# A change to a kernel

A Trainium2 kernel in Tile. Each change is traced through the code before it is run; then its result is given, and at the end why.

## The inputs

From the reference program:

~~~python
D_MODEL = 1024
BATCH = 1
SEQ = 1024
DEPTH = 1
DEC_BATCH = 1
DEC_SEQ = 64
PAST_LEN = 256
CHUNK = 64
SB_HEADS = 16
SB_HEAD_DIM = 64
SB_WIDTH = SB_HEADS * SB_HEAD_DIM
CONV_CH = D_MODEL
CONV_WIDTH = 31
MEM_TOKENS = 256
MEM_HEADS = 4
MEM_HEAD_DIM = D_MODEL // MEM_HEADS
MEM_WIDTH = MEM_HEADS * MEM_HEAD_DIM
N_BRANCH = 3
FFN_DIM = 2816
FFN_CONV_WIDTH = 3
Q_BLOCK = 128
NORM_EPS = 1e-6
IN_WIDTH = 3 * SB_WIDTH + 2 * CONV_CH + MEM_WIDTH + N_BRANCH * D_MODEL
kernel_name = 'stickbreak_conformer_memory_streaming_encoder'
_drawn_inputs = setup_inputs
def setup_inputs(seed: int = 0) -> dict:
    key = jax.random.key(seed)
    ks = iter(jax.random.split(key, 40))
    def nrm(shape, scale=1.0):
        return jax.random.normal(next(ks), shape, jnp.float32) * scale
    def gain(shape):
        return 1.0 + nrm(shape, 0.02)
    L = DEPTH
    return {
        'x_prompt': nrm((BATCH, SEQ, D_MODEL)),
        'x_sample': nrm((DEC_BATCH, DEC_SEQ, D_MODEL)),
        'mem_prompt': nrm((BATCH, MEM_TOKENS, D_MODEL)),
        'cache_sb_k': nrm((L, DEC_BATCH, SB_HEADS, PAST_LEN, SB_HEAD_DIM)),
        'cache_sb_v': nrm((L, DEC_BATCH, SB_HEADS, PAST_LEN, SB_HEAD_DIM)),
        'state_conv': nrm((L, DEC_BATCH, CONV_WIDTH - 1, CONV_CH), 0.5),
        'state_ffn_conv': nrm((L, DEC_BATCH, FFN_CONV_WIDTH - 1, 2 * FFN_DIM)),
        'cache_mem_k': nrm((L, DEC_BATCH, MEM_HEADS, MEM_TOKENS, MEM_HEAD_DIM)),
        'cache_mem_v': nrm((L, DEC_BATCH, MEM_HEADS, MEM_TOKENS, MEM_HEAD_DIM)),
        'g_mem': gain((L, D_MODEL)),
        'w_mem_kv': nrm((L, D_MODEL, 2 * MEM_WIDTH), D_MODEL ** -0.5),
        'g_mix_pre': gain((L, D_MODEL)),
        'g_mix_post': gain((L, D_MODEL)),
        'w_in': nrm((L, D_MODEL, IN_WIDTH), D_MODEL ** -0.5),
        'w_sb_o': nrm((L, SB_WIDTH, D_MODEL), SB_WIDTH ** -0.5),
        'conv_dw_w': nrm((L, CONV_WIDTH, CONV_CH), CONV_WIDTH ** -0.5),
        'conv_dw_b': nrm((L, CONV_CH), 0.02),
        'conv_ln_g': gain((L, CONV_CH)),
        'conv_ln_b': nrm((L, CONV_CH), 0.02),
        'w_conv_o': nrm((L, CONV_CH, D_MODEL), CONV_CH ** -0.5),
        'w_mem_o': nrm((L, MEM_WIDTH, D_MODEL), MEM_WIDTH ** -0.5),
        'w_out': nrm((L, D_MODEL, D_MODEL), D_MODEL ** -0.5),
        'g_ffn_pre': gain((L, D_MODEL)),
        'g_ffn_post': gain((L, D_MODEL)),
        'w_ffn_up': nrm((L, D_MODEL, 2 * FFN_DIM), D_MODEL ** -0.5),
        'ffn_dw_w': nrm((L, FFN_CONV_WIDTH, 2 * FFN_DIM), FFN_CONV_WIDTH ** -0.5),
        'w_ffn_down': nrm((L, FFN_DIM, D_MODEL), FFN_DIM ** -0.5),
    }
def setup_inputs(seed=0):
    import zlib
    import numpy as np
    out = dict(_drawn_inputs(seed))
    spreads = {}
    factors = {'g_mem': 8.071,
     'g_mix_post': 3.441,
     'conv_ln_g': 4.233,
     'conv_ln_b': 5.188,
     'g_ffn_pre': 2.871,
     'g_ffn_post': 17.99,
     'cache_sb_k': 3.071}
    for name, (base, spread) in spreads.items():
        noise = np.random.default_rng([zlib.crc32(name.encode()), seed]).standard_normal(out[name].shape)
        drawn = base * np.exp(spread * noise) if base else spread * noise
        out[name] = __import__('jax').numpy.asarray(drawn.astype(out[name].dtype))
    for name, factor in factors.items():
        out[name] = (out[name] * factor).astype(out[name].dtype)
    return out
~~~

## The kernel

This version passes the check below. Parts that the changes do not touch are left out, as marked.

~~~python
from contextlib import ExitStack
import concourse.bass as bass
import concourse.tile as tile
from concourse import mybir
from concourse.masks import make_identity, make_upper_triangular
from concourse._compat import with_exitstack
F32 = mybir.dt.float32
F32R = mybir.dt.float32r
BF16 = mybir.dt.bfloat16
AF = mybir.ActivationFunctionType
ALU = mybir.AluOpType
AX = mybir.AxisListType
PSUM = bass.MemoryType.PSUM
DRAM = bass.MemoryType.DRAM
P = 128
D = 1024
NK = D // P
TP = 1024
TS = 64
T = TP + TS
# ... lines 21 to 27 left out
NO = TP + 2 + TS
HW = 4 * 274
CH = ((0, 364), (364, 362), (726, 362))
# ... lines 31 to 44 left out
def encoder_step(ctx: ExitStack, tc: tile.TileContext, I, O):
    nc = tc.nc
    ACT, DVE, POOL, PE, SP = nc.scalar, nc.vector, nc.gpsimd, nc.tensor, nc.sync
    cp = ctx.enter_context(tc.tile_pool(name="cp", bufs=1))
    held = ctx.enter_context(ExitStack())
    wp = held.enter_context(tc.tile_pool(name="wp", bufs=2, reuse_waits="tile"))
    hp = held.enter_context(tc.tile_pool(name="hp", bufs=NK, reuse_waits="tile"))
    banks = ctx.enter_context(ExitStack())
    pp = banks.enter_context(tc.tile_pool(name="pp", bufs=2, space=PSUM))
    dp = ctx.enter_context(tc.tile_pool(name="dp", bufs=1, space=DRAM))
# ... lines 55 to 64 left out
    mean = cp.tile([P, P], F32, name="mean")
    POOL.memset(mean, 1.0 / D)
# ... lines 67 to 81 left out
    def split(hi, lo, src):
        ACT.copy(out=hi, in_=src)
        DVE.tensor_tensor(out=lo, in0=src, in1=hi.bitcast(F32), op=ALU.subtract)
    def split_scaled(hi, lo, src, col):
        ACT.activation(hi, src, AF.Copy, scale=col)
        DVE.scalar_tensor_tensor(
            out=lo, in0=src, scalar=col, in1=hi.bitcast(F32), op0=ALU.mult, op1=ALU.subtract
# ... lines 89 to 91 left out
    units = [(nm, i) for i in range(NK) for nm in ("cb", "ca", "qm", "ga", "gb")] + [("gc", i) for i in range(NK)]
    base = {"cb": CB, "ca": CA, "qm": CM, "ga": GA, "gb": GB, "gc": GC}
# ... lines 94 to 104 left out
            r = wp.tile([P, NK, P], F32, tag="wraw", name=f"wraw{i}", bufs=3)
# ... lines 106 to 114 left out
            hi = wp.tile([P, NK, P], F32R, tag="whi", name=f"whi{i}")
# ... lines 116 to 118 left out
    def next_w(ahead=2):
# ... lines 120 to 127 left out
        raws.pop(i, None)
        return ready.pop(i)
# ... lines 130 to 135 left out
    def dense_steps(r, chunks, evac, name, kouter=False, ahead=2, tags=("mm",) * 3, lag=0):
        w = next_w(ahead)
        if kouter:
            ps = [bank(tags[i], f"{name}_{i}") for i in range(len(chunks))]
            order = [(k + lag * (ci == 2), ci, k) for k in range(NK) for ci in range(len(chunks))]
            for _, ci, k in sorted(order):
                t0, n = chunks[ci]
                mms(ps[ci][:, :n], w, r, k, (slice(None), slice(t0, t0 + n)), k == 0, k == NK - 1)
                if k == NK - 1:
                    evac(ps[ci][:, :n], t0, n)
                yield k == NK - 1
            return
        for ci, (t0, n) in enumerate(chunks):
            ps = bank(tags[ci], f"{name}_{ci}")
            for k in range(NK):
                mms(ps[:, :n], w, r, k, (slice(None), slice(t0, t0 + n)), k == 0, k == NK - 1)
                if k == NK - 1:
                    evac(ps[:, :n], t0, n)
                yield k == NK - 1
    def dense(*args, **kw):
        for end in dense_steps(*args, **kw):
            if end:
                yield
    def run(g):
        for _ in g:
            pass
    def act_rows(name):
        hi = [hp.tile([P, HW], F32R, tag="ah", name=f"{name}h{k}")[:, :T] for k in range(NK)]
        lo = [hp.tile([P, HW], F32R, tag="al", name=f"{name}l{k}")[:, :T] for k in range(NK)]
        return hi, lo
    def rstd_of(ms, n, pool, name, tag="rstd", bufs=4):
        r = pool.tile([P, 1], F32, tag=tag, name=name, bufs=bufs)
        POOL.tensor_scalar(out=r[:n], in0=ms[:n], scalar1=EPS, scalar2=None, op0=ALU.add)
        POOL.tensor_tensor(out=r[:n], in0=r[:n], in1=mhalf[:n], op=ALU.pow)
        return r
    def segs(t0, n, gap):
        out = []
        if t0 < TP:
            m = min(n, TP - t0)
            out.append((0, m, t0))
        if t0 + n > TP:
            s = max(t0, TP)
            out.append((s - t0, t0 + n - s, s + gap))
        return out
    def layer_norm(t, tile_of):
# ... lines 181 to 190 stand in the diff
        PE.matmul(mu[:, :n], mean, s[:, :n], start=True, stop=True)
# ... lines 192 to 206 stand in the diff
        yield
        rs = bank("z", f"lrs{t}")
        PE.matmul(rs[:, :n], mean[:n, :], dg[:n, :n], start=True, stop=True)
# ... lines 210 to 217 stand in the diff
    with ExitStack() as st:
        ep = st.enter_context(tc.tile_pool(name="ep", bufs=1, reuse_waits="tile"))
        cw = ep.tile([P, 248], F32, name="cw")
        cst = ep.tile([P, NK * 30], F32, name="cst")
        grow = ep.tile([NK, P], F32, tag="cs", name="grow", bufs=2)
        SP.dma_start(out=grow, in_=I["g_mem"][0].rearrange("(r c) -> r c", c=P))
        def token_tile(src, n, name, tag):
            xt = ep.tile([P, D], F32, tag=tag, name=name, bufs={"qm": 4, "sg": 1}.get(tag, 2))
            SP.dma_start(out=xt[:n], in_=src)
            return xt
        def rstd_raw(xt, n, name, tag="rstd", bufs=4):
            junk = ep.tile([P, D], BF16, tag="junk", name=f"junk_{name}", bufs=1)
            ms = ep.tile([P, 1], F32, tag="ms", name=f"ms_{name}", bufs=4)
            ACT.activation(junk[:n], xt[:n], AF.Square, scale=1.0 / 32.0, accum_out=ms[:n])
            return rstd_of(ms, n, ep, f"rstd_{name}", tag, bufs)
        def norm(xt, n, name):
            r = rstd_raw(xt, n, name)
            DVE.tensor_scalar_mul(xt[:n], xt[:n], r[:n, 0:1])
        def turn(tiles, hi, lo, t0, gcol, name):
            n = sum(m for _, m in tiles)
            def piece(k):
                ps = bank("z" if k % 2 else "tr", f"{name}_{k}")
                o = 0
                for xt, m in tiles:
                    PE.transpose(ps[:, o : o + m], xt[:m, k * P : (k + 1) * P], ident[:m, :m])
                    o += m
                split_scaled(hi(k)[:, t0 : t0 + n], lo(k)[:, t0 : t0 + n], ps[:, :n], gcol[:, k : k + 1])
            return [lambda k=k: piece(k) for k in range(NK)]
        def x_tile(t):
            src = I["x_prompt"][0][t * P : (t + 1) * P, :] if t < 8 else I["x_sample"][0]
            return token_tile(src, rows_of(t), f"x{t}", XTAG[t])
        def vec_in(rows, n, c):
            ps = bank("tr", f"vecT{c}")
            PE.transpose(ps[:, :n], rows, ident[:n, :n])
            (DVE.tensor_copy if c == 0 else ACT.copy)(out=vec[:, c : c + n], in_=ps[:, :n])
        XTAG = ("qm",) * 4 + ("gt", "gt", "u", "u", "sg")
        hT = act_rows("h")
        mt = [ep.tile([P, D], F32, tag="ost", name=f"mem{i}", bufs=2) for i in range(2)]
# ... lines 256 to 262 left out
        def vec_rows():
            rows = ep.tile([40, P], F32, tag="cs", name="vrows", bufs=2)
# ... lines 265 to 267 left out
        def x_group(ts):
            return [lambda t=t: norm(xts[t], rows_of(t), f"x{t}") for t in ts] + turn(
                [(xts[t], rows_of(t)) for t in ts], lambda k: hT[0][k], lambda k: hT[1][k], ts[0] * P, g_pre_c, f"xT{ts[0]}"
            )
        def small_inputs():
# ... lines 273 to 276 left out
            rst = ep.tile([30, D], F32, tag="acc", name="rst", bufs=2)
            SP.dma_start(out=rst, in_=I["state_conv"][0, 0])
            rfs = ep.tile([88, P], F32, tag="cs", name="rfs", bufs=2)
# ... lines 280 to 300 left out
        with tc.manual_schedule(engines={mybir.EngineType.Activation}):
# ... lines 302 to 306 left out
        def mem_kv(kv):
            acc = [bank(tag, f"mkv{kv}_{i}") for i, tag in enumerate(("mm", "mm", "mm", "av"))]
            for k in range(NK):
                wh, wl = (w.rearrange("p k c -> p (k c)") for w in next_w())
                for i, ps in enumerate(acc):
# ... lines 312 to 316 left out
                if k < NK - 1:
                    yield
            stage = []
            for a in range(2):
                st = ep.tile([P, D], F32, tag="ost", name=f"mst{kv}{a}", bufs=2)
                ACT.activation(st[:, 0:512], acc[2 * a], AF.Copy, scale=rmem[a][:, 0:1])
                DVE.tensor_scalar_mul(st[:, 512:D], acc[2 * a + 1], rmem[a][:, 0:1])
# ... lines 324 to 329 left out
            yield
# ... lines 331 to 346 left out
        def drain(n):
            owed[0] += n
            while owed[0] >= 1 and bg:
                bg.pop(0)()
                owed[0] -= 1
            owed[0] = min(owed[0], 1.0)
        def conv_ops(i, u):
            acc = ep.tile([P, 1118], F32, tag="acc", name=f"acc{i}", bufs=2)
            def first():
                ACT.activation(acc, u[:, 0:1118], AF.Identity, bias=cb_c[:, i : i + 1], scale=cw[:, i : i + 1])
            def tap(t):
                DVE.scalar_tensor_tensor(
                    out=acc, in0=u[:, t : t + 1118], scalar=cw[:, t * 8 + i : t * 8 + i + 1], in1=acc,
                    op0=ALU.mult, op1=ALU.add,
                )
            def last():
                SP.dma_start(out=d_cc[i * P : (i + 1) * P, 0:TP], in_=acc[:, 0:TP])
                SP.dma_start(out=d_cc[i * P : (i + 1) * P, TP:T], in_=acc[:, 1054:1118])
            return [first] + [lambda t=t: tap(t) for t in range(1, 31)] + [last]
        def conv_state(i, u):
            tp = bank("tr", f"cs{i}")
            PE.transpose(tp[:30, 0:P], u[:, 1024:1054], ident)
            PE.transpose(tp[:30, P : 2 * P], u[:, 1118:1148], ident)
            cs = ep.tile([30, 2 * P], F32, tag="cs", name=f"cso{i}", bufs=2)
            ACT.copy(out=cs, in_=tp[:30, : 2 * P])
            SP.dma_start(out=O["conv_state_prompt"][0, 0][:, i * P : (i + 1) * P], in_=cs[:, 0:P])
            SP.dma_start(out=O["conv_state_sample"][0, 0][:, i * P : (i + 1) * P], in_=cs[:, P : 2 * P])
        def mem_attention(h, qh, ql):
            ost = [ep.tile([P, T], F32, tag="ost", name=f"ost{h}{j}", bufs=2) for j in range(2)]
            kr = ep.tile([P, 2, 256], F32, tag="mst", name=f"ckr{h}", bufs=2)
# ... lines 377 to 379 left out
            ckh = ep.tile([P, 2, 256], F32R, tag="ck", name=f"ckh{h}", bufs=2)
            ckl = ep.tile([P, 2, 256], F32R, tag="ck", name=f"ckl{h}", bufs=2)
# ... lines 382 to 386 left out
            yield
# ... lines 388 to 394 left out
            def softmax(sc, n, m, pt, name):
                mx = ep.tile([P, 2], F32, tag="mx", name=f"mx{name}", bufs=4)
                sm = ep.tile([P, 2], F32, tag="sm", name=f"sm{name}", bufs=4)
                DVE.tensor_reduce(
                    out=mx[:n, :m], in_=sc[:n, : 256 * m].rearrange("p (a b) -> p a b", b=256), op=ALU.max, axis=AX.X
                )
                DVE.tensor_scalar_mul(mx[:n, :m], mx[:n, :m], -1.0 / 16.0)
                for a in range(m):
                    ACT.activation(
                        pt[:n, a, :], sc[:n, a * 256 : (a + 1) * 256], AF.Exp, bias=mx[:n, a : a + 1],
                        scale=1.0 / 16.0, accum_out=sm[:n, a : a + 1],
                    )
                DVE.reciprocal(sm[:n, :m], sm[:n, :m])
                for a in range(m):
                    DVE.tensor_scalar_mul(pt[:n, a, :], pt[:n, a, :], sm[:n, a : a + 1])
            for g in range(2):
                pt = ep.tile([P, 4, 256], F32, tag="b", name=f"mp{h}{g}", bufs=4)
                for b in range(2):
                    sc = bank("z", f"msc{h}{g}{b}")
                    for a in range(2):
                        scores(sc[:, a * 256 : (a + 1) * 256], 4 * g + 2 * b + a, mkh[h], mkl[h])
                    softmax(sc, P, 2, pt[:, 2 * b : 2 * b + 2, :], f"{h}{g}{b}")
                    yield
                yield
                ph = ep.tile([P, 2, 512], F32R, tag="b", name=f"mph{h}{g}", bufs=4)
                pl = ep.tile([P, 2, 512], F32R, tag="b", name=f"mpl{h}{g}", bufs=4)
                for a in range(2):
                    tp = bank("tr", f"mpT{h}{g}{a}")
                    for t in range(4):
                        PE.transpose(tp[:, t * P : (t + 1) * P], pt[:, t, a * P : (a + 1) * P], ident)
                    split(ph[:, a, :], pl[:, a, :], tp)
                yield
                for j in range(2):
                    o = bank("z", f"mo{h}{g}{j}")
                    c = slice(h * 256 + j * P, h * 256 + (j + 1) * P)
                    for a in range(2):
                        PE.matmul(o, mvh[a][:, c], ph[:, a, :], start=a == 0, stop=False)
                        PE.matmul(o, mvh[a][:, c], pl[:, a, :], start=False, stop=False)
                        PE.matmul(o, mvl[a][:, c], ph[:, a, :], start=False, stop=a == 1)
                    ACT.copy(out=ost[j][:, g * 512 : (g + 1) * 512], in_=o)
                yield
            sc = bank("z", f"msc{h}s")
# ... lines 437 to 447 stand in the diff
                    PE.matmul(
                        o[:, j * TS : (j + 1) * TS], vr[:, a, j * P : (j + 1) * P], pf[:, a * TS : (a + 1) * TS],
                        start=a == 0, stop=a == 1,
                    )
            for j in range(2):
                ACT.copy(out=ost[j][:, TP:T], in_=o[:, j * TS : (j + 1) * TS])
                SP.dma_start(out=d_om[(2 * h + j) * P : (2 * h + j + 1) * P, :], in_=ost[j])
            yield
        mem_gens = []
        def step_mem(n=1):
            for _ in range(n):
                while mem_gens:
                    try:
                        next(mem_gens[0])
# ... lines 462 to 473 stand in the diff
        def conv_b(i):
            sg = ep.tile([P, T], F32, tag="sg", name=f"sg{i}", bufs=1)
            u = ep.tile([P, 1148], F32, tag="u", name=f"u{i}", bufs=2)
            us[i] = (sg, u)
            def evac(ps, t0, n):
                ACT.activation(sg[:, t0 : t0 + n], ps, AF.Sigmoid)
            yield from dense(hT, CH, evac, f"cb{i}")
        def conv_a(i):
            sg, u = us[i]
            def evac(ps, t0, n):
                for o, m, c in segs(t0, n, 60):
                    c0 = c + 30 if c < TP else c
                    DVE.tensor_tensor(
                        out=u[:, c0 : c0 + m], in0=ps[:, o : o + m], in1=sg[:, t0 + o : t0 + o + m], op=ALU.mult
                    )
            yield from dense(hT, CH, evac, f"ca{i}")
        def start_conv(i):
            drain(len(bg))
            _, u = us.pop(i)
            POOL.memset(u[:, 0:30], 0.0)
            POOL.tensor_copy(out=u[:, 1054:1084], in_=cst[:, i * 30 : (i + 1) * 30])
            bg.extend(conv_ops(i, u))
            conv_state(i, u)
        def mem_q(i):
            qmh[i] = ep.tile([P, T], F32R, tag="qm", name=f"qmh{i}", bufs=4)
            qml[i] = ep.tile([P, T], F32R, tag="qm", name=f"qml{i}", bufs=4)
            def evac(ps, t0, n):
                split(qmh[i][:, t0 : t0 + n], qml[i][:, t0 : t0 + n], ps)
            yield from dense(hT, CH, evac, f"qm{i}")
        def pace(g, ops):
            for _ in g:
                drain(ops)
                step_mem()
        todo = [None] * 3
        vrows = []
        slab = 0
        for kv in range(2):
            for _ in mem_kv(kv):
                slab += 1
                if slab == 6:
                    rmem += [rstd_raw(mt[i], P, f"mem{i}", "rmem", 2) for i in range(2)]
                if slab < NT:
                    xts.append(x_tile(slab))
                if slab == 1:
                    vrows.append(vec_rows())
                if slab == 2:
                    vec_in(vrows[0], 40, NK)
                if slab in (4, 8, 9):
                    todo += x_group({4: (0, 1, 2, 3), 8: (4, 5, 6, 7), 9: (8,)}[slab])
                if slab == 8:
                    todo += [lambda h=h: key_turn(h) for h in range(4)]
                if slab == 10:
                    todo.append(small_inputs)
                for _ in range(4):
                    if todo and (f := todo.pop(0)):
                        f()
# ... lines 530 to 540 stand in the diff
            elif nm == "ca":
                pace(conv_a(i), 2.2)
                start_conv(i)
            elif nm == "qm":
                pace(mem_q(i), 2.2)
# ... lines 546 to 565 stand in the diff
            step_mem()
        while live:
            g = live.pop(0)
            if next(g, 0) is None:
# ... lines 570 to 577 stand in the diff
        kept = []
        def project(p, S):
            waiting = []
            def free():
                return p < 2 or all(u.over for u in weave.units[p - 2])
            def keep_q():
                if "qd" not in S:
                    for nm in ("qd", "ql"):
                        S[nm] = [ap.tile([P, T], F32R, tag=nm, name=f"{nm}{p}{i}", bufs=4) for i in range(2)]
                for ps, t0, n in waiting:
                    c = slice(t0, t0 + n)
                    split(S["qd"][0][:, c], S["ql"][0][:, c], ps)
                    weave.work((n, n))
                waiting.clear()
            for end in dense_steps(hT, QCH, lambda *a: waiting.append(a), f"q{p}"):
                if waiting and free():
                    keep_q()
                yield end
            if waiting:
                weave.until(free)
                keep_q()
            for q in (S["qd"], S["ql"]):
                for d, s, e in ((1, 64, 64), (1, 0, 64), (0, 64, 0)):
                    SP.dma_start(out=q[d][s : s + 64, :].bitcast(F32), in_=q[0][e : e + 64, :].bitcast(F32))
            vpast = ap.tile([P, 2, P], F32, tag="vpr", name=f"vpr{p}", bufs=2)
            def load_past(dst, src):
                for i in range(2):
                    SP.dma_start(
                        out=dst[:, :, 64 * i : 64 * i + 64], in_=src[0, 0, 2 * p + i].rearrange("(a p) d -> p a d", p=P)
                    )
            load_past(vpast, I["cache_sb_v"])
            S["vpast"] = vpast
            def token_major(ps, t0, n, nm, out_p, out_s, after=None, guard=None):
                weave.until(lambda: len(kept) < 2)
                kept.append((nm, t0))
                f = ap.tile([P, 384], F32, tag="kvf", name=f"{nm}f{p}_{t0}", bufs=2)
                ACT.copy(out=f[:, :n], in_=ps)
                done = weave.work((n, 0))
                def turn():
                    kept.remove((nm, t0))
                    tp = bank("tr", f"{nm}T{p}_{t0}")
# ... lines 619 to 624 left out
                    sg = ap.tile([P, 384], F32, tag="kvs", name=f"{nm}s{p}_{t0}", bufs=2)
                    ACT.copy(out=sg[:, : m * P], in_=tp[:, : m * P])
                    if after:
                        after(tp, m)
                    for i in range(2):
                        SP.dma_start(
                            out=out_p[0, 0, 2 * p + i, t0 : t0 + m * P].rearrange("(a p) d -> p a d", p=P),
                            in_=sg[:, : m * P].rearrange("p (a c) -> p a c", c=P)[:, :, 64 * i : 64 * i + 64],
                        )
                    if rest:
                        sn = sg[P - rest :, m * P : m * P + P]
                        ACT.copy(out=sn, in_=tp[P - rest :, m * P : m * P + P])
                        if nm == "v":
                            DVE.tensor_copy(out=S["vn"][P - rest :, :], in_=sn)
                        for i in range(2):
                            SP.dma_start(out=out_s[0, 0, 2 * p + i], in_=sn[:, 64 * i : 64 * i + 64])
                weave.late(turn, done, n, after is not None, guard)
# ... lines 642 to 646 left out
            def k_split(dst, ps, c):
                n = c.stop - c.start
                hi = ap.tile([P, 384], F32R, tag="kh", name=f"kh{p}_{n}_{c.start}", bufs=2)
# ... lines 650 to 663 left out
            yield from dense_steps(hT, QCH, evac_k, f"k{p}")
# ... lines 665 to 679 left out
            yield from dense_steps(hT, QCH, evac_v, f"v{p}", kouter=p == NK - 1, lag=3)
        def stick(rows, groups, n, be, r):
            for zt, c0, m in groups:
                ACT.activation(be[:rows, c0 : c0 + m], zt[:rows, :m], AF.Sigmoid, scale=0.125)
                ACT.activation(r[:rows, c0 : c0 + m], zt[:rows, :m], AF.Sigmoid, scale=-0.125)
        def sticks(rows, n, be, r):
            rv = r[:rows, 0:n][:, ::-1]
            DVE.tensor_tensor_scan(out=rv, data0=rv, data1=rv, initial=1.0, op0=ALU.mult, op1=ALU.min)
            DVE.tensor_tensor(out=be[:rows, 0 : n - 1], in0=be[:rows, 0 : n - 1], in1=r[:rows, 1:n], op=ALU.mult)
        def unit(p, S, i, c):
            hr = slice(64 * i, 64 * i + 64)
            qd, ql, ks = S["qd"][i], S["ql"][i], S["ks"][i]
            bes, scores, rest = [], [], []
            def score(tb, gi, k0, m, cell):
                q = slice(tb * P, (tb + 1) * P)
                n = P * (tb + 1)
                if gi == 0:
                    if tb < 4:
                        be = ap.tile([P, 512], F32, tag="bes", name=f"be{p}{i}{tb}", bufs=4)
                        cell.append(ap.tile([P, 512], F32, tag="rs", name=f"r{p}{i}{tb}", bufs=2))
# ... lines 700 to 702 left out
                    bes.append(be)
                z = bank("z", f"z{p}{i}{tb}_{k0}")
                kk = slice(k0, k0 + m)
                PE.matmul(z[:, :m], qd[:, q], ks[:, kk], start=True, stop=False)
                dg = k0 <= tb * P < k0 + m
                PE.matmul(z[:, :m], ql[:, q], ks[:, kk], start=False, stop=not dg)
                if dg:
                    o = tb * P - k0
                    PE.matmul(z[:, o : o + P], identb, maskb, start=False, stop=True)
                be, r = bes[-1], cell[0]
# ... lines 713 to 722 left out
            acc = []
            def turn(b):
# ... lines 725 to 727 left out
                if b < c:
                    for a in range(2):
                        for e in range(2):
                            o = a * 256 + e * P
                            PE.transpose(tp[:, o : o + P], bes[e][:, (2 * b + a) * P : (2 * b + a + 1) * P], ident)
                    split(hi, lo, tp)
                    order = ((2 * b, 0, 0), (2 * b + 1, 0, 256))
                else:
                    PE.transpose(tp[:, 0:P], bes[1][:, (2 * c + 1) * P : (2 * c + 2) * P], ident)
                    for e in range(2):
                        PE.transpose(tp[:, (1 + e) * P : (2 + e) * P], bes[e][:, 2 * c * P : (2 * c + 1) * P], ident)
                    split(hi[:, 0:384], lo[:, 0:384], tp[:, 0:384])
                    order = ((2 * c, 0, P), (2 * c + 1, P, 0))
                split_of[b] = (hi, lo, order)
            def values(b):
                if b == 0:
                    acc.append(bank("av", f"av{p}{i}{c}"))
                av = acc[0]
                hi, lo, order = split_of.pop(b)
                for j, t0, o in order:
# ... lines 748 to 750 left out
                if b == c:
# ... lines 752 to 754 left out
                    os_ = ap.tile([P, 256], F32, tag="os", name=f"os{p}{i}{c}", bufs=2)
                    DVE.tensor_tensor(out=os_[hr, :], in0=av[hr, :256], in1=tmp[hr, :], op=ALU.add)
# ... lines 757 to 759 left out
        def sample_unit(p, S, i):
# ... lines 761 to 764 left out
            def scores():
# ... lines 766 to 771 left out
                be = ap.tile([P, 512], F32, tag="bes", name=f"bes{p}{i}", bufs=4)
                r = ap.tile([P, 512], F32, tag="rs", name=f"rs{p}{i}", bufs=2)
# ... lines 774 to 776 left out
            def turn():
# ... lines 778 to 781 left out
                sf = ap.tile([P, 3 * TS], F32, tag="sf", name=f"sf{p}{i}", bufs=1)
                ACT.copy(
                    out=sf.rearrange("p (a t) -> p a t", a=3),
                    in_=tp[:, : 3 * P].rearrange("p (a t) -> p a t", a=3)[:, :, P - TS :],
                )
                cell.append(sf)
            def values():
                sf = cell[1]
                av = bank("av", f"avs{p}{i}")
                for a in range(2):
                    PE.matmul(av[:, :TS], S["vpast"][:, a, :], sf[:, a * TS : (a + 1) * TS], start=a == 0, stop=False)
                PE.matmul(av[:, :TS], S["vn"], sf[:, 2 * TS :], start=False, stop=True)
                os_ = ap.tile([P, 256], F32, tag="os", name=f"oss{p}{i}", bufs=2)
# ... lines 795 to 801 left out
        class Line:
# ... lines 803 to 816 left out
            def end(self):
                return self.busy[-1][1] if self.busy else 0.0
        class Weave:
# ... lines 820 to 834 left out
            def work(self, sizes, at=None):
                at = (self.now if at is None else at) + self.HOP
# ... lines 837 to 841 left out
            def add(self, units):
# ... lines 843 to 847 left out
            def value(self, force):
# ... lines 849 to 851 left out
                self.vq.pop(0)
# ... lines 853 to 858 left out
            def later(self, force):
# ... lines 860 to 864 left out
                self.lq.pop(0)
# ... lines 866 to 871 left out
            def turn(self, force):
# ... lines 873 to 875 left out
                self.tq.pop(0)
# ... lines 877 to 881 left out
                g, long = u.values.pop(0)
# ... lines 883 to 886 left out
            def score(self, force):
# ... lines 888 to 890 left out
                behind = max(self.act.end, self.dve.end) - self.now > self.BACK
                if not force and (self.zq_ready > self.now or self.z_free[-2] > self.now or self.r_free[-2] > self.now or behind):
                    return 0.0
                self.zq.pop(0)
# ... lines 895 to 900 left out
                self.z_free.append(done + 0.1)
                if scan:
                    done = self.dve.put(done + 0.1, 0.15 + 0.00208 * scan)
                    done = self.dve.put(done, self.dve_time(scan))
                    self.r_free.append(done)
                    u.ready = max(u.ready, done + 0.15)
                if last:
                    self.tq += [(u, g, k, i == 0, i == len(u.turns) - 1) for i, (g, k) in enumerate(u.turns)]
                return took
            def take(self, force=False):
                for queue, piece in ((self.vq, self.value), (self.lq, self.later), (self.tq, self.turn), (self.zq, self.score)):
                    if queue and (took := piece(force)):
                        self.now += took
                        return took
                return 0.0
            def left(self):
                return self.zq or self.tq or self.vq or self.lq
            def mix(self, steps):
                for i, _ in enumerate(steps):
                    if i % (3 * NK) == 0:
                        self.work((1024, 1024))
                    self.now += self.STEP
                    while self.left() and self.take():
                        pass
            def until(self, cond):
                n = 0
                while not cond():
                    if not self.take():
                        self.now += 0.1
                        n += 1
                        if n > 60:
                            self.take(force=True)
                            n = 0
            def finish(self):
                self.until(lambda: not self.left())
        weave = Weave()
        def attend(p, S):
            units = []
            for i in range(2):
# ... lines 940 to 960 stand in the diff
                            live.append(g)
                yield
            while live:
                g = live.pop(0)
                if next(g, 0) is None:
                    live.append(g)
        S = {}
        weave.mix(beside_norms(project(0, S)))
        for p in range(NK - 1):
            attend(p, S)
            S = {}
            weave.mix(project(p + 1, S))
        attend(NK - 1, S)
        mem_ops = act_rows("om")
        def mem_row(k):
            raw = ap.tile([P, T], F32, tag="qd", name=f"omr{k}", bufs=4)
            SP.dma_start(out=raw, in_=d_om[k * P : (k + 1) * P, :])
            split(mem_ops[0][k], mem_ops[1][k], raw)
        for k in range(5):
            mem_row(k)
        for _ in range(8):
            if not weave.take():
                weave.now += 0.46
        def silu_row(k):
            raw = ap.tile([P, T], F32, tag="qd", name=f"cvr{k}", bufs=4)
            SP.dma_start(out=raw, in_=d_silu[k * P : (k + 1) * P, :])
            return raw
        def mem_out(m):
            gt = ap.tile([P, T], F32, tag="ks", name=f"mgt{m}", bufs=4)
            SP.dma_start(out=gt, in_=d_gate[2][m * P : (m + 1) * P, :])
            def evac(ps, t0, n):
                DVE.tensor_tensor(out=gt[:, t0 : t0 + n], in0=ps, in1=gt[:, t0 : t0 + n], op=ALU.mult)
            late_rows = list(range(5, NK)) if m == 0 else []
            for i, end in enumerate(dense_steps(mem_ops, CH, evac, f"mo{m}", kouter=m in (0, NK - 1))):
                if late_rows and i % 3 == 0:
                    mem_row(late_rows.pop(0))
                yield end
            SP.dma_start(out=d_mg[m * P : (m + 1) * P, :], in_=gt)
        cv_raw = []
# ... lines 1000 to 1007 left out
    NG = 274
    RW = 2 + 4 * NG
    right = ctx.enter_context(ExitStack())
    op = right.enter_context(tc.tile_pool(name="op", bufs=1, side="right", reuse_waits="tile"))
# ... lines 1012 to 1019 left out
    def project_out(j, ops, name, before, after):
        for m in range(NK):
# ... lines 1022 to 1025 left out
            def evac(ps, t0, n):
                g = gt[:, t0 : t0 + n]
                DVE.tensor_tensor(out=g, in0=ps, in1=g, op=ALU.mult)
                mg = merged[:, m, t0 : t0 + n]
                DVE.tensor_tensor(out=mg, in0=mg, in1=g, op=ALU.add)
            last = name == "sb" and m == NK - 1
            run(dense(
                ops, CH, evac, f"{name}{m}", kouter=m in (0, NK - 1) and not last,
# ... lines 1034 to 1039 left out
    X, ws = [None, None], []
# ... lines 1041 to 1043 left out
    def sub(out, a, b):
        DVE.tensor_tensor(out=out, in0=a, in1=b, op=ALU.subtract)
    y_tiles = tuple(range(NT))
    ow = ctx.enter_context(ExitStack())
    opw = ow.enter_context(tc.tile_pool(name="opw", bufs=1, reuse_waits="tile"))
# ... lines 1049 to 1051 left out
        raw = wp.tile([P, D], F32, tag="wraw", name=f"wor{k}", bufs=3)
# ... lines 1053 to 1064 left out
    def turn_bank(name):
        return bank("tr", name) if ff is None else ff.tile([P, 2, 512], F32, tag="ff", name=name, bufs=4)[:, 0, :]
    def turn_some(dt, gap=0.6, rest=1.2):
        now[0] += dt
        if turns and turns[0][0] <= now[0] and turned[0] + gap <= now[0]:
            turns.pop(0)[1]()
            turned[0] = now[0]
        if others and othered[0] + rest <= now[0]:
            others.pop(0)()
            othered[0] = now[0]
    def residual(t):
        xt = wp.tile([P, D], F32, tag="wraw", name=f"xr{t}", bufs=3)
# ... lines 1077 to 1082 left out
        hi = wp.tile([P, NK, P], F32R, tag="whi", name=f"mgh{t}")
# ... lines 1084 to 1091 left out
    def finish(t, xt, ys):
# ... lines 1093 to 1096 left out
        if t == 8:
            ysum = op.tile([P, T], F32, tag="row", name="ysum", bufs=4)[:, :D]
            for e in range(2):
                c = slice(e * 512, e * 512 + 512)
                ACT.copy(out=ysum[:n, c], in_=ys[e][TS : 2 * TS, :])
                DVE.tensor_tensor(out=ysum[:n, c], in0=ysum[:n, c], in1=ys[e][:n, :], op=ALU.add)
# ... lines 1103 to 1105 left out
        POOL.tensor_tensor(out=ms[:n, 0:1], in0=ms[:n, 0:1], in1=ms[:n, 1:2], op=ALU.add)
        r = rstd_of(ms[:, 0:1], n, op, f"or{t}")
        for e in range(2):
            c = slice(e * 512, e * 512 + 512)
            DVE.scalar_tensor_tensor(out=tt[:n, c], in0=yv[e], scalar=r[:n, 0:1], in1=gpost[:n, c], op0=ALU.mult, op1=ALU.mult)
        DVE.tensor_tensor(out=xt[:n], in0=xt[:n], in1=tt[:n], op=ALU.add)
# ... lines 1112 to 1115 left out
        DVE.tensor_scalar_mul(tt[:n], xt[:n], r2[:n, 0:1])
        return tt, n
    def turn_group(group, wait, then):
        t0 = group[0][0]
        c0 = 2 + (t0 * P if t0 < 8 else TP + 2)
        w = sum(m for _, _, m in group)
        def piece(k):
            ps = turn_bank(f"h2T{t0}_{k}")
            o = 0
            for _, xx, m in group:
# ... lines 1126 to 1133 left out
    def tiles_a():
        X[0] = x_tiles(
# ... lines 1136 to 1138 left out
    def sums(g, j0, j1):
        if g == 0 and X[0] is None:
# ... lines 1141 to 1143 left out
        def form(j, src):
            return lambda: split(*(x[:, :, j0:j1] for x in X[g][j]), src)
# ... lines 1146 to 1166 left out
    def w_tile(pool, tag, name, bufs=None):
# ... lines 1168 to 1172 left out
    for oi, t in enumerate(y_tiles):
# ... lines 1174 to 1178 left out
        elif oi + 1 == NT - 1:
            xts[y_tiles[oi + 1]] = residual(y_tiles[oi + 1])
        elif oi + 2 == NT - 1:
            gate_w.append(wp.tile([P, NK, P], F32, tag="wraw", name="gw0", bufs=3))
            value_w.append(op.tile([P, NK, P], F32, name="vw0"))
            w_load(0)
        ys = [bank("mm" if oi % 2 else "z", f"y{t}_{e}") for e in range(2)]
# ... lines 1186 to 1194 left out
        tt, n = finish(t, xts.pop(t), ys)
# ... lines 1196 to 1202 left out
    ff = banks.enter_context(tc.tile_pool(name="ff", bufs=4, space=PSUM, reuse_waits="tile"))
    bp = held.enter_context(tc.tile_pool(name="bp", bufs=1, reuse_waits="tile"))
    wf = [wp.tile([P, NK, P], F32R, tag=("whi", "wlo")[j % 2], name=f"wf{j}") for j in range(4)]
    wf.append(w_tile(op, "row", "wf4", 4).bitcast(F32R))
    wf.append(wp.tile([P, NK, P], F32, tag="wraw", name="wf5", bufs=3).bitcast(F32R))
    wf.append(w_tile(op, "row", "wf6", 4).bitcast(F32R))
    gate_w.append(wp.tile([P, NK, P], F32, tag="wraw", name="gw1", bufs=3))
# ... lines 1210 to 1213 left out
    def w_form(f, j):
# ... lines 1215 to 1219 left out
        if j == 1:
            DVE.tensor_tensor(out=s1, in0=w21, in1=w22, op=ALU.add)
            sub(s2, s1, w11)
        elif j == 2:
            sub(s3, w11, w21)
        elif j == 4:
# ... lines 1226 to 1230 left out
    def product(f, j, gs, steps=None):
        both = ff.tile([P, 2, 512], F32, tag="ff", name=f"ff{f}_{j}{gs[0]}", bufs=4)
        w = wf[j]
        for i, g in enumerate(gs):
            xh, xl = X[g][j]
            ps = both[:, i, :NG]
            for k in range(4):
# ... lines 1238 to 1240 left out
                if steps:
                    steps(0.4)
# ... lines 1243 to 1246 left out
        def add(out, a):
            DVE.tensor_tensor(out=out, in0=a, in1=ps, op=ALU.add)
# ... lines 1249 to 1251 left out
        elif j == P6:
            add(g2, g1)
        elif j == P7:
            add(v1, g2)
        elif j == P5:
            add(g2, g2)
            add(v2, v1)
        elif j == P3:
            add(g2, g2)
        elif j == P2:
            add(g1, g1)
        else:
            add(v1, v1)
    fl = flast.rearrange("p (r f) -> p f r", r=4)
    def conv(f, half):
        raw, m = mf[:, 2 * half + f % 2, :], half * NF + f
        acc = mf[:, 4 + (2 * f + half) % 3, 0:NO]
# ... lines 1269 to 1271 left out
        ACT.activation(acc, raw[:, 0:NO], AF.Copy, scale=fw[:, m : m + 1])
        for t in (1, 2):
            DVE.scalar_tensor_tensor(
                out=acc, in0=raw[:, t : NO + t], scalar=fw[:, t * 44 + m : t * 44 + m + 1], in1=acc,
                op0=ALU.mult, op1=ALU.add,
            )
        return acc
    accs = {}
    def after(f, j):
        if j == 0:
            accs[f] = conv(f, 0)
        elif j == 1:
            ACT.activation(accs[f], accs[f], AF.Gelu_apprx_tanh)
            accs[f, "v"] = conv(f, 1)
        elif j == 3:
            ga, va = accs.pop(f), accs.pop((f, "v"))
            DVE.tensor_tensor(out=ga, in0=ga, in1=va, op=ALU.mult)
# ... lines 1289 to 1292 left out
    X[1] = x_tiles(lambda j, e: bp.tile([P, 4, NG], F32R, name=f"xb{j}{e}"))
    for j in range(7):
        product(0, j, (0,), lambda dt: turn_some(dt, 0.7, 0.4))
    while turns or others:
# ... lines 1297 to 1312 left out
    yp = ctx.enter_context(tc.tile_pool(name="yp", bufs=8, space=PSUM, reuse_waits="tile"))
    gp = ctx.enter_context(tc.tile_pool(name="gp", bufs=1, reuse_waits="tile"))
# ... lines 1315 to 1323 left out
    def g_load(f0, nf, t0, nt):
        hi, lo = (gp.tile([P, GC], F32R, tag=f"g{e}", name=f"g{f0}_{t0}{e}", bufs=2) for e in "hl")
        n = nt * nf
        raw = gp.tile([P, GC], F32, tag="gr", name=f"g{f0}_{t0}r", bufs=2)[:, :n]
# ... lines 1328 to 1338 left out
    def down(y, f, g, i, c, e):
# ... lines 1340 to 1343 left out
        PE.matmul(y, gh[:, i, c], wl[:, HALF[e]], start=False, stop=last and gl is None)
        if gl is not None:
# ... lines 1346 to 1350 left out
    def close_half(t, y, e, o, ms):
        n = rows_of(t)
        c = HALF[e]
        if t == 8:
            ACT.copy(out=o[:n, c], in_=y[TS : 2 * TS, :])
            DVE.tensor_tensor(out=o[:n, c], in0=o[:n, c], in1=y[:n, :], op=ALU.add)
            y = o[:, c]
        ACT.activation(junk[:n], y[:n], AF.Square, scale=1.0 / 32.0, accum_out=ms[:n, e : e + 1])
        DVE.tensor_tensor(out=o[:n, c], in0=y[:n], in1=gpo[:n, c], op=ALU.mult)
    def close(t, o, ms):
        n = rows_of(t)
        r = gp.tile([P, 1], F32, tag="rstd", name=f"fr{t}", bufs=4)
        POOL.tensor_scalar(out=r[:n], in0=ms[:n, 1:2], scalar1=ms[:n, 0:1], scalar2=EPS, op0=ALU.add, op1=ALU.add)
        POOL.tensor_tensor(out=r[:n], in0=r[:n], in1=mhalf[:n], op=ALU.pow)
        dst = O["y_prompt"][0][t * P : (t + 1) * P, :] if t < 8 else O["y_sample"][0]
        x1 = x1s.pop(t)
        for c in HALF if t == 7 else (slice(0, D),):
            DVE.scalar_tensor_tensor(out=o[:n, c], in0=o[:n, c], scalar=r[:n, 0:1], in1=x1[:n, c], op0=ALU.mult, op1=ALU.add)
            SP.dma_start(out=dst[:, c], in_=o[:n, c])
    def y_banks(t):
        return [yp.tile([P, 512], F32, tag="y", name=f"dn{t}_{e}", bufs=8) for e in range(2)]
# ... lines 1372 to 1382 left out
    for f in range(NF):
# ... lines 1384 to 1390 left out
        if f == 5:
# ... lines 1392 to 1399 left out
            late = ctx.enter_context(tc.tile_pool(name="late", bufs=1, reuse_waits="tile"))
            gpo = late.tile([P, D], F32, name="gfpost")
            junk = late.tile([P, 512], BF16, name="junk")
# ... lines 1403 to 1423 left out
    for t in rest:
# ... lines 1425 to 1427 left out
        for f0, nf in CHUNK:
            i += 1
            load_chunk(i)
            g = loaded.pop((t, f0))
# ... lines 1432 to 1457 left out
def kernel(**inputs):
# ... lines 1459 to 1463 left out
    for name in _INS:
        a = np.ascontiguousarray(inputs[name])
        arrays[f"in_{name}"] = a
        ins[name] = nc.dram_tensor(f"in_{name}", a.shape, mybir.dt.from_np(a.dtype), kind="ExternalInput").ap()
    for name, shape in _OUTS:
        outs[name] = nc.dram_tensor(f"out_{name}", shape, F32, kind="ExternalOutput").ap()
# ... lines 1470 to 1472 left out
    return tuple(r.results[0][f"out_{name}"] for name, _ in _OUTS)
~~~

## The check

Each version is built for the chip and then run in the instruction-level simulator with its race detector on. The run must end, and the outputs must be finite and agree with the reference within bounds. A version can fail by a data race, a semaphore race, a deadlock, NaN or inf, wrong values, a read of memory that it has not written, or a refusal by the build. The simulator fills memory that was never written with NaN and refuses most reads of bytes that still belong to an earlier tile. Tile gives a tile its slot at its first write; tiles of one tag take their slots in the order in which the code first writes them, while other ready work may be reordered; a deadlock over slots is found when the kernel is built. The race detector takes semaphore waits and drains, with what follows from them, as order. Queue order serves between TensorE's matmuls and transposes, except in the row-tile case below; on another engine it does not order a compute instruction's write after an earlier compute instruction's read, whatever the distance. It also counts as data races, when nothing orders them, two engines on one PSUM bank and 32-partition quadrant, reads included; two matmuls from different row tiles of one tiling mode into one bank and quadrant; and two Pool instructions in which different Q7 cores both read or both write the same 16 partitions, the cores being counted from each operand's start partition. A wait on an engine's compute instruction covers its earlier compute instructions. Most reads of SBUF or PSUM bytes last written under another tensor's name are refused, padding included.

## Change 1, to the kernel above

~~~diff
--- before.py
+++ after.py
@@ -181,10 +181,12 @@
         n = rows_of(t)
         cols = slice(t * P, t * P + n)
         def big(kind):
-            return tile_of(kind, [P, NK * P], f"l{kind}{t}").rearrange("p (k t) -> p k t", k=NK)[:, :, :n]
+            return tile_of(kind, [P, NK * P], f"l{kind}{t}", t).rearrange("p (k t) -> p k t", k=NK)[:, :, :n]
         ct = big("c")
         SP.dma_start(out=ct, in_=d_cc[:, cols].rearrange("(k p) t -> p k t", p=P))
-        s = tile_of("s", [P, P], f"ls{t}")
+        yield
+        small = tile_of("s", [P, 3 * P], f"ls{t}", t)
+        s, v, dg = (small[:, P * i : P * i + P] for i in range(3))
         DVE.tensor_reduce(out=s[:, :n], in_=ct.rearrange("p k t -> p t k"), op=ALU.add, axis=AX.X)
         yield
         mu = bank("z", f"lmu{t}")
@@ -192,15 +194,13 @@
         DVE.tensor_tensor(out=ct, in0=ct, in1=mu[:, :n].unsqueeze(1).to_broadcast([P, NK, n]), op=ALU.subtract)
         sq = big("q")
         ACT.activation(sq, ct, AF.Square)
-        s = tile_of("v", [P, P], f"lv{t}")
-        DVE.tensor_reduce(out=s[:, :n], in_=sq.rearrange("p k t -> p t k"), op=ALU.add, axis=AX.X)
+        DVE.tensor_reduce(out=v[:, :n], in_=sq.rearrange("p k t -> p t k"), op=ALU.add, axis=AX.X)
         yield
         var = bank("av", f"lvar{t}")
-        PE.matmul(var[:n, 0:1], s[:, :n], mean[:, 0:1], start=True, stop=True)
+        PE.matmul(var[:n, 0:1], v[:, :n], mean[:, 0:1], start=True, stop=True)
         vr = lnr[:n, t : t + 1]
         ACT.activation(vr, var[:n, 0:1], AF.Identity, bias=epsc[:n, 0:1])
         POOL.tensor_tensor(out=vr, in0=vr, in1=mhalf[:n], op=ALU.pow)
-        dg = tile_of("d", [P, P], f"ld{t}")
         DVE.tensor_scalar(
             out=dg[:n, :n], in0=ident[:n, :n], scalar1=vr, scalar2=float(D), op0=ALU.mult, op1=ALU.mult
         )
@@ -210,8 +210,9 @@
         DVE.tensor_tensor(out=ct, in0=ct, in1=rs[:, :n].unsqueeze(1).to_broadcast([P, NK, n]), op=ALU.mult)
         for k in range(NK):
             ACT.activation(ct[:, k, :], ct[:, k, :], AF.Identity, bias=lb_c[:, k : k + 1], scale=lg_c[:, k : k + 1])
-        ACT.activation(sq, ct, AF.Sigmoid)
-        DVE.tensor_tensor(out=ct, in0=ct, in1=sq, op=ALU.mult)
+        sg = big("q")
+        ACT.activation(sg, ct, AF.Sigmoid)
+        DVE.tensor_tensor(out=ct, in0=ct, in1=sg, op=ALU.mult)
         SP.dma_start(out=d_silu[:, cols].rearrange("(k p) t -> p k t", p=P), in_=ct)
         yield
     norms = list(range(NT))
@@ -437,11 +438,13 @@
             scores(sc[:TS, :256], 8, ckh, ckl)
             pt = ep.tile([TS, 1, 256], F32, tag="pts", name=f"mp{h}s", bufs=1)
             softmax(sc, TS, 1, pt, f"{h}s")
+            yield
             tp = bank("tr", f"mpT{h}s")
             for a in range(2):
                 PE.transpose(tp[:, a * TS : (a + 1) * TS], pt[:, 0, a * P : (a + 1) * P], ident[:TS, :TS])
             pf = ep.tile([P, 2 * TS], F32, tag="cs", name=f"mpf{h}", bufs=2)
             ACT.copy(out=pf, in_=tp[:, : 2 * TS])
+            yield
             o = bank("z", f"mo{h}s")
             for j in range(2):
                 for a in range(2):
@@ -462,12 +465,12 @@
                         break
                     except StopIteration:
                         mem_gens.pop(0)
-        def gate(j, i):
+        def gate(j, i, steps=dense):
             gt = ep.tile([P, T], F32, tag="gt", name=f"gt{j}_{i}", bufs=2)
             def evac(ps, t0, n):
                 ACT.activation(gt[:, t0 : t0 + n], ps, AF.Sigmoid)
-            for _ in dense(hT, CH, evac, f"g{j}_{i}"):
-                yield
+            for end in steps(hT, CH, evac, f"g{j}_{i}"):
+                yield end
             SP.dma_start(out=d_gate[j][i * P : (i + 1) * P, :], in_=gt)
         qmh, qml = {}, {}
         us = {}
@@ -530,11 +533,16 @@
         todo += [lambda a=a: value_split(a) for a in range(2)]
         for f in todo:
             f()
-        def ep_tile(kind, shape, name):
-            tag, bufs = {"c": ("qm", 4), "q": ("u", 2), "s": ("mst", 2), "v": ("ck", 2), "d": ("cs", 2)}[kind]
+        def ep_tile(kind, shape, name, t):
+            tag, bufs = {
+                "q": (("u", 2),) * 8,
+                "s": (("mst", 2), ("mst", 2), ("junk", 1)) * 3,
+                "c": (("acc", 2),) * 2 + (("sg", 1),) + (("qm", 4),) * 4 + (("acc", 2),),
+            }[kind][t]
             return ep.tile(shape, F32, tag=tag, name=name, bufs=bufs)
         live = []
         ticks = 0
+        order = ctx.enter_context(ExitStack())
         for nm, i in units:
             if nm == "cb":
                 pace(conv_b(i), 2.2)
@@ -546,20 +554,23 @@
                 if i % 2:
                     mem_gens.append(mem_attention(i // 2, [qmh[i - 1], qmh[i]], [qml[i - 1], qml[i]]))
             elif nm == "gc":
-                for _ in gate(2, i):
-                    step_mem()
+                if i == 1:
+                    order.enter_context(tc.manual_schedule(engines={mybir.EngineType.PE}))
+                for end in gate(2, i, dense_steps):
+                    if end:
+                        step_mem()
                     if bg:
-                        drain(3)
-                    elif not mem_gens:
-                        ticks += 2.6
-                        while ticks >= 1:
-                            ticks -= 1
-                            if len(live) < 3 and norms and len(norms) > 1:
-                                live.append(layer_norm(norms.pop(0), ep_tile))
-                            if live:
-                                g = live.pop(0)
-                                if next(g, 0) is None:
-                                    live.append(g)
+                        if end:
+                            drain(3)
+                        continue
+                    ticks += 1
+                    if ticks % 5 == 0:
+                        if len(live) < 3 and len(norms) > 1:
+                            live.append(layer_norm(norms.pop(0), ep_tile))
+                        if live:
+                            g = live.pop(0)
+                            if next(g, 0) is None:
+                                live.append(g)
             else:
                 pace(gate(("ga", "gb").index(nm), i), 1.8)
         while mem_gens:
@@ -570,8 +581,6 @@
                 live.append(g)
     with ExitStack() as st:
         ap = st.enter_context(tc.tile_pool(name="atp", bufs=1, reuse_waits="tile"))
-        order = ctx.enter_context(ExitStack())
-        order.enter_context(tc.manual_schedule(engines={mybir.EngineType.PE}))
         vn_of = [ap.tile([P, P], F32, name=f"vn{i}") for i in range(2)]
         for i in range(2):
             POOL.memset(vn_of[i][0 : P - TS, :], 0.0)
@@ -940,21 +949,18 @@
                 units += [unit(p, S, i, c) for c in (0, 2, 1, 3)] + [sample_unit(p, S, i)]
             weave.units.append(units)
             weave.add(units)
-        def ap_tile(kind, shape, name):
+        def ap_tile(kind, shape, name, t):
             tag, bufs, w = {
-                "c": ("be7", 1, 1024), "q": ("r1", 1, 1024), "s": ("os", 2, 256), "v": ("os", 2, 256), "d": ("sf", 1, 192)
+                "c": ("be7", 1, 1024), "q": ("r1", 1, 1024), "s": ("rs", 2, 512)
             }[kind]
             return ap.tile([P, w], F32, tag=tag, name=name, bufs=bufs)[:, : shape[1]]
         def beside_norms(steps):
             live, count = [], 0
             for _ in steps:
                 count += 1
-                if count in (1, 2) and norms:
-                    live.append(layer_norm(norms.pop(0), ap_tile))
-                    next(live[-1])
-                if count >= 30 and count % 5 == 0:
-                    if len(live) < 2 and norms:
-                        live.append(layer_norm(norms.pop(0), ap_tile))
+                if count == 1:
+                    live += [layer_norm(t, ap_tile) for t in norms]
+                if count in (1, 10) or count >= 30 and count % 5 == 0:
                     if live:
                         g = live.pop(0)
                         if next(g, 0) is None:
~~~

### Trace

1. The hunks, in order.
 - `layer_norm` hunk 1: `tile_of` gains `t`. A new `yield` follows the `ct` DMA. One `[P, 384]` tile `small` holds s, v and dg.
 - Hunk 2: v and dg become slices of `small`, so tiles "v" and "d" disappear.
 - Hunk 3: the sigmoid goes to a second "q" tile, `sg`.
 - `mem_attention` tail: two more yields.
 - `gate`: takes `steps` and yields `end`.
 - `ep_tile`: tags by t. "q" is u; "s" is mst, mst, junk in turn; "c" is acc, acc, sg, qm×4, acc.
 - gc loop: manual PE order from `i == 1`; norms are stepped on every fifth `dense_steps` yield once `bg` is empty, with no `mem_gens` test.
 - Attention start: the old opening of `order` is removed.
 - `ap_tile`: "s" goes to rs (2 slots, 512 wide). `beside_norms` makes all remaining norms live at once.

2. Do the slices of `small` fit? s is columns 0:128, v 128:256, dg 256:384. In mst (512 floats) that fits. In junk, `[P, D]` BF16 is 2048 bytes and 384 F32 take 1536. In ap, `[:, :384]` of 512 fits. Each slice is read only where written: `s[:, :n]`, `v[:, :n]`, `dg[:n, :n]`. The matmul operands are SBUF F32, as before.

3. Does `sg` read or hold anything wrong? ACT writes `sg` completely from `ct` and DVE reads it in the same generator step. sq is likewise written by ACT and consumed by DVE's v reduce within one step. No u tile is held across a yield, so two u slots cannot lock here.

4. When does the gc loop start stepping norms? `conv_ops` gives 1 + 30 + 1 = 32 operations. Between `start_conv(i)` calls the drains are qm 6.6, ga 5.4, gb 5.4, cb 6.6, ca 6.6, a total of 30.6, so `bg` is never empty early. The fraction left in `owed` at i = 7 is about 0.2. After `start_conv(7)`, qm7, ga7 and gb7 drain 17.4, so 17 are popped and 15 remain. gc0 pops 9, leaving 6. gc1 pops 3 at its first end and 3 at its second, so `bg` is empty at step 16 of 24. Counting starts at gc1 step 17.

5. Is head 3's memory attention in the way in ep? The printed generator has 1 + 10 + 3 = 14 yields. It starts at ga7, so piece 12 (sample scores) falls at gc1's last end, 13 at gc2 step 8 and 14 at gc2 step 16. Norm 0 loads c at gc1 step 21, s at gc2 step 2 and mu at gc2 step 12. Norm 1's s comes at gc2 step 22, after piece 14. If kr and vr are the two mst tiles, kr is free after piece 1 and vr after piece 14, so PE order stays consistent. The line that allocates vr is left out. The four qm tiles' last read is piece 12, and norm 3 comes later. acc, sg and u are free once the last convolution's operations end. No inversion shows here.

6. How many norms start in ep? `CH` has 3 chunks and NK = 8, so `dense_steps` yields 24 times a unit. Ticks: 8 in gc1 plus 6 × 24 = 144, hence 152, and `ticks % 5 == 0` gives 30 events. Each norm now takes six `next` calls: c, s, mu, var, rs, end.
 Running the rotation:
 - Events 1, 2 and 3 add norms 0, 1 and 2.
 - Norm 0 ends at event 13 and norm 3 is added at 14.
 - Norm 1 ends at 18 and norm 4 is added at 19.
 - Norm 2 ends at 20 and norm 5 is added at 21.
 - Event 30 is norm 4's var step, with `live` holding 3, 5 and 4.
 Norm 6 would be added at event 32, norm 7 at 37. The closing `while live:` finishes 3, 4 and 5 but pops nothing from `norms`. So `norms` is [6, 7, 8].

7. Does the old pacing contradict this count? The old code gave 2.6 events per chunk end from gc2, 18 × 2.6 = 46 events, with five calls a norm. Eight norms need about 40, so only norm 8 was left over. The old one-slot be7 therefore served one norm, which agrees with a passing kernel.

8. What does `beside_norms` do with three? `live` is [6, 7, 8], all with "c" in ("be7", 1, 1024).
 - count 1: `next` on 6, c6 DMA takes be7.
 - count 10: 7, c7 must wait for be7.
 - count 30: 8, c8 waits behind c7.
 - 35, 40, 45: s6, s7, s8.
 - 50: `PE.matmul(mu...)` of 6.
 - 55: the same of 7.
 - 65: var of 6. The projection has 72 steps, so rs of 6 comes in the trailing `while live:`.
 be7 is released only after norm 6's last access to ct, the DMA to `d_silu`, which follows the rs6 matmul.

9. Can the scheduler put rs6 ahead of mu7? `order.enter_context(tc.manual_schedule(engines={mybir.EngineType.PE}))` was entered at gc1 on `ctx`'s stack. The old code held the same order over this projection, and no printed line closes it before. PE therefore keeps code order: mu7, then rs6. The cycle is mu7 ← s7 ← c7 ← be7 ← norm 6's store ← rs6 ← mu7. A drain of `live` in the trailing `while live:` keeps the same rotation, so a shorter projection changes nothing.

10. Does the new rs tag add a second one? Three `small` tiles share two rs slots. small8 waits for small6, whose dg is last read by rs6, while mu8 stands before rs6 in PE order. This is a second cycle of the same kind.

11. Could the count be off enough to rescue it? Leaving only norm 8 needs event 37, tick 185. With 15 operations still in `bg` at gc0 only 152 ticks exist. Two norms left would close the be7 cycle as well.

12. Weighing: spaces and operands look sound, and the ep part shows no inversion. The reduced pace leaves norms 6, 7 and 8 to a pool with one be7 slot under fixed PE order. That cycle holds on every schedule and should be found while slots are assigned, before any simulated value. The forecast is a deadlock.

Verdict before the run: it deadlocks (chance of passing: 6 in 100).

### Result

The version deadlocked.

~~~text
DeadlockException: Deadlock detected!
Tile lc7_6337 (needed by I-6338, InstDMACopy from kernel.py::186) is waiting for a slot of tag 'be7' of pool 'atp' (bufs=1); all of that tag's slots are held by lc6_6301.
Tile vpr2_7878 (needed by I-7879, InstDMACopy from kernel.py::614) is waiting for a slot of tag 'vpr' of pool 'atp' (bufs=2); all of that tag's slots are held by vpr0_6392, vpr1_6976.
Tile whi68_6742 (needed by I-6744, InstTensorCopy from kernel.py::83) is waiting for a slot of tag 'whi' of pool 'wp' (bufs=2); all of that tag's slots are held by whi66_6402, whi67_6540.
Tile wraw71_7310 (needed by I-7311, InstDMACopy from kernel.py::110) is waiting for a slot of tag 'wraw' of pool 'wp' (bufs=3); all of that tag's slots are held by wraw68_6544, wraw69_6746, wraw70_6990.
If the tiles on a line above must be live at the same time, raise bufs= for their tag or give some of them another tag.
  line 1476, in kernel: with tile.TileContext(nc) as tc:
~~~

## Trying a fix

Steps 6, 8 and 9 found it: lc7_6337, norm 7's load, waits for the one be7 slot that lc6_6301 holds. The vpr, whi and wraw lines stand behind it. The repair must leave only norm 8, as ep_tile's eight entries intend; step 10's rs cycle goes too.

~~~diff
--- before.py
+++ after.py
@@ -576,5 +576,7 @@
         while mem_gens:
             step_mem()
-        while live:
+        while live or len(norms) > 1:
+            if len(live) < 3 and len(norms) > 1:
+                live.append(layer_norm(norms.pop(0), ep_tile))
             g = live.pop(0)
             if next(g, 0) is None:
~~~

The closing loop now admits norms 6 and 7 at events 32 and 37, so beside_norms gets only norm 8, with be7 and rs to itself. Norm 6's s follows norm 3's end (31), norm 7's follows norm 4's (36), and norm 7's c finds acc free, so no PE-order cycle arises. No space is added. The remaining risk is a second fault hidden by the first, likely between head 3's tail and norm 0 over mst. Chance of passing: 80 in 100.

The patched version passed the check.

The pass confirms that ending ep with norm 8 alone breaks the `be7` cycle; the patched version was not run on a chip. The patch cures the fault for the check. The matmuls of norms 6 and 7 now stand after the gc matmuls and before the first projection in PE order. "The repair must leave only norm 8" is too strong: `beside_norms` could finish each norm before starting the next. That whi and wraw "stand behind it" is only likely, since `next_w` is partly left out.

## Why change 1 failed

The rule, from the code and the check's statement on slots, is that a one-slot tag serves two tiles only if everything that frees the first can run before anything that needs the second in a fixed engine order. The earlier kernel also had one `be7` slot and the same PE order, but its pacing left only norm 8 for `beside_norms`.

On a chip. The build stops while the instructions are being ordered, so no program exists and nothing reaches a chip.

The trace in hindsight. Step 9 decided it, with the count in step 6. The recount agrees: about 0.2 owed at i = 7, 15 operations left before gc0, 152 ticks, 30 events, norm 6 due at event 32 and norm 7 at 37. Step 5 rested on left-out lines for the vr tile; the patched version keeps that part as it was and passed, so no deadlock arises there. The second cycle of step 10, three `small` tiles on two rs slots, is sound by the code, but the message does not name it. The patched version lacks it, since only norm 8 remains.

To carry over. When a change alters how often interleaved generators are stepped, or how many calls each needs, count how many are left for the next pool. Compare that with the slots of every tag they hold across a fixed engine order.
